# A change to a kernel

A Trainium2 kernel in Tile for eight cores. Each change is traced through the code before it is run; then its result is given, and at the end why.

## The inputs

From the reference program:

~~~python
D_MODEL = 1024
BATCH = 1
SEQ = 512
DEPTH = 1
D_SC = 512
SC_KERNEL = 3
D_POOL = 512
POOL_WINDOWS = (2, 4, 8, 16)
N_POOL_GROUPS = 4
POOL_GROUP = D_POOL // N_POOL_GROUPS
POOL_OUT_GROUP = D_MODEL // N_POOL_GROUPS
D_CONF = 512
CONF_KERNEL = 31
N_DIFF_HEADS = 4
DIFF_HEAD_DIM = 64
D_DIFF_QK = N_DIFF_HEADS * 2 * DIFF_HEAD_DIM
D_DIFF_V = N_DIFF_HEADS * 2 * DIFF_HEAD_DIM
Q_BLOCK = 128
N_BRANCHES = 4
N_IN = 3 * D_SC + D_POOL + 2 * D_CONF + 2 * D_DIFF_QK + D_DIFF_V + N_BRANCHES * D_MODEL
D_FF = 2816
FFN_KERNEL = 3
EPS = 1e-6
kernel_name = "hybrid_parallel_gated_mixers"
_first_inputs = setup_float32
_narrow_inputs = setup_float32
~~~

The reference program's inputs, by name, type and shape, before any split over the cores:

~~~text
x: bfloat16 [1, 512, 1024]
mix_norm: bfloat16 [1, 1024]
w_in: bfloat16 [1, 1024, 8704]
sc_conv: bfloat16 [1, 3, 512]
sc_out: bfloat16 [1, 512, 1024]
pool_w: bfloat16 [1, 4, 128, 256]
pool_scale: bfloat16 [1, 1024]
conf_conv: bfloat16 [1, 31, 512]
conf_conv_b: bfloat16 [1, 512]
conf_ln_g: bfloat16 [1, 512]
conf_ln_b: bfloat16 [1, 512]
conf_out: bfloat16 [1, 512, 1024]
q_norm: bfloat16 [1, 64]
k_norm: bfloat16 [1, 64]
lambda_q1: bfloat16 [1, 64]
lambda_k1: bfloat16 [1, 64]
lambda_q2: bfloat16 [1, 64]
lambda_k2: bfloat16 [1, 64]
diff_subln: bfloat16 [1, 128]
diff_out: bfloat16 [1, 512, 1024]
w_o: bfloat16 [1, 1024, 1024]
ffn_norm: bfloat16 [1, 1024]
ffn_up: bfloat16 [1, 1024, 5632]
ffn_conv: bfloat16 [1, 3, 5632]
ffn_down: bfloat16 [1, 2816, 1024]
~~~

## The kernel

This version passes the check below.

~~~python
import numpy as np
from concourse import bass, mybir
from concourse.libnrt import ArmIdentity
from concourse.kernels.custom_comms.operand import get_peer_info
BF = mybir.dt.bfloat16
FP16 = mybir.dt.float16
F32 = mybir.dt.float32
ALL = ("core_a", "core_b", "hbm")
Q4 = ("core_a", "core_b")
GROUP = [list(range(8))]
ACT = mybir.ActivationFunctionType
OP = mybir.AluOpType
EPS = 1e-6
NEG = -1e30
HALO = 32
OWN = 256
LOC = HALO + OWN
S = 512
def input_shard_spec():
    return {
        "sc_conv": (None, None, Q4),
        "sc_out": (None, None, Q4),
        "pool_w": (None, Q4, None, None),
        "pool_scale": (None, Q4),
        "conf_conv": (None, None, Q4),
        "conf_conv_b": (None, Q4),
        "conf_ln_g": (None, Q4),
        "conf_ln_b": (None, Q4),
        "conf_out": (None, None, Q4),
        "diff_out": (None, None, Q4),
        "ffn_down": (None, ALL, None),
    }
def _cores():
    return {a.logical: a.pa for a in (ArmIdentity(k, n=128) for k in range(128))}
def _bf16(a):
    import ml_dtypes
    return np.ascontiguousarray(a.astype(ml_dtypes.bfloat16))
def _halo():
    out = np.ones((2, 96, 1), np.float32)
    out[0, 0:HALO] = 0.0
    return out
def _bands():
    out = np.zeros((8, 128, 512), np.float32)
    s = np.arange(128)[:, None]
    t = np.arange(128)[None, :]
    for g, w in enumerate((2, 4, 8, 16)):
        inside = (s <= t) & (s > t - w)
        edge = inside / np.minimum(t + 1, w) - (s == t)
        inner = inside / w - (s == t)
        before = (s - 128 > t - w) / w
        for h in range(2):
            o = out[2 * g + h]
            o[:, 0:128] = inner if h else edge
            o[:, 128:256] = inner
            o[:, 256:384] = before
            if h:
                o[0:HALO, 384:512] = before[128 - HALO:]
    return out
def kernel(tc, ins, outs):
    nc = tc.nc
    pid = nc.partition_id()
    q4 = nc.snap(pid // 2)
    half = nc.snap(pid % 2)
    E = mybir.EngineType
    with tc.sbuf_pool(name="sb", bufs=1) as pool, tc.psum_pool(name="ps", bufs=7) as psum:
        with tc.manual_schedule(engines={E.PE, E.DVE, E.Activation, E.Pool, E.SP}):
            _body(tc, nc, pool, psum, ins, outs, pid, q4, half)
def _body(tc, nc, pool, psum, ins, outs, pid, q4, half):
    def sb(shape, name, dt=BF, tag=None):
        return pool.tile(shape, dt, name=name, tag=tag or name)
    def ps():
        return psum.tile([128, 512], F32, name="ps", tag="ps")
    def psb(dt=BF):
        return psum.tile([128, 1024], dt, name="psb", tag="ps")
    mm, tr = nc.tensor.matmul, nc.tensor.transpose
    V, A, P = nc.vector, nc.scalar, nc.gpsimd
    AX = mybir.AxisListType.X
    I32 = mybir.dt.int32
    ident_d = nc.inline_tensor(_bf16(np.eye(128)), name="ident_c")
    later_d = nc.inline_tensor(np.stack([np.zeros((128, 1), np.float32), np.ones((128, 1), np.float32)]), name="later_c")
    bands_d = nc.inline_tensor(_bf16(_bands()), name="bands_c")
    halo_d = nc.inline_tensor(_halo(), name="halo_c")
    xw = sb([96, 3, 1024], "xw")
    ident = sb([128, 128], "ident")
    hm = sb([96, 1], "hm", F32)
    ones_bf = sb([128, 128], "ones_bf")
    V.memset(ones_bf[:], 1.0)
    ones_row = ones_bf[:].unsqueeze(1).broadcast_to([128, 4, 128])
    junk = sb([128, 1024], "junk")
    xin = ins["x"][0]
    nc.sync.dma_start(out=xw[:, 1, :], in_=xin[bass.ds(half * 256 + 64, 96), :])
    nc.gpsimd.dma_start(out=ident[:], in_=ident_d[:, :])
    nc.scalar.dma_start(out=xw[HALO:96, 0, :], in_=xin[bass.ds(half * 256, 64), :])
    A.activation(junk[:, 0:1], ones_bf[:, 0:1], ACT.Sqrt)
    nc.sync.dma_start(out=xw[0:HALO, 0, :], in_=xin[bass.ds(half * 224, HALO), :])
    nc.scalar.dma_start(out=xw[:, 2, :], in_=xin[bass.ds(half * 256 + 160, 96), :])
    nc.scalar.dma_start(out=hm[:], in_=halo_d[bass.ds(half, 1), :, :].rearrange("o p n -> (o p) n"))
    later = sb([128, 1], "later", F32)
    nc.scalar.dma_start(out=later[:], in_=later_d[bass.ds(half, 1), :, :].rearrange("o p n -> (o p) n"))
    parB = sb([32, 128], "parB")
    V.memset(parB[:], 0.0)
    eps = sb([128, 1], "eps", F32)
    V.memset(eps[:], EPS)
    nhalf = sb([128, 2], "nhalf", F32)
    V.memset(nhalf[:], -0.5)
    qTz = sb([128, 2, 256], "qTz", FP16)
    V.memset(qTz[:], 0.0)
    parA = sb([8, 128], "parA")
    parC = sb([31, 128], "parC")
    parD = sb([10, 128], "parD")
    parK = sb([2, 128], "parK")
    fcv = sb([6, 352], "fcv")
    nc.gpsimd.dma_start(out=parC[:, :], in_=ins["conf_conv"][0])
    nc.gpsimd.dma_start(out=parA[:, :], in_=ins["mix_norm"][0].rearrange("(k p) -> k p", p=128))
    R = {n: i for i, n in enumerate(("conf_conv_b", "conf_ln_g", "conf_ln_b", "diff_subln",
                                     "lambda_q1", "lambda_k1", "lambda_q2", "lambda_k2", "sc_conv"))}
    def prow(eng, n, cols=128, c0=0, rows=1):
        src = ins[n][0] if rows > 1 else ins[n][:, :]
        return eng.dma_start(out=parB[R[n]:R[n] + rows, c0:c0 + cols], in_=src)
    for n in ("conf_conv_b", "lambda_q1", "lambda_k1", "lambda_q2", "lambda_k2"):
        prow(nc.gpsimd, n, 64 if n[0] == "l" else 128)
    chain = []
    def load(out, in_, depth=3):
        d = nc.sync.dma_start(out=out, in_=in_)
        if len(chain) >= depth:
            tc.add_manual_dep(d.ins, chain[-depth].ins.name, mybir.DependencyInfo(mybir.DependencyClass.Sync, mybir.DependencyReason.DATA), reason="pace")
        chain.append(d)
    wz_src = ins["w_in"][0][:, 0:4608].rearrange("(k p) (i q n) -> p k i q n", p=128, i=9, q=4)
    wz = sb([128, 8, 9, 128], "wz")
    slot = {"q": 0, "k": 1, "a": 2, "g": 3, "v": 4, "pool": 5, "b": 6, "c": 7, "x": 8}
    col = {"b": 0, "c": 1, "x": 2, "pool": 3, "a": 4, "g": 5, "q": 6, "k": 7, "v": 8}
    def load_z(n):
        load(out=wz[:, :, slot[n], :], in_=wz_src[:, :, col[n], bass.ds(q4, 1), :], depth=2 if n in "cxb" else 4)
    def wzt(n, k):
        return wz[:, k, slot[n], :]
    masks = sb([128, 896], "masks")
    bands = sb([128, 512], "bands")
    for n in ("q", "k", "g"):
        load_z(n)
    for d in range(2):
        nc.sync.dma_start(out=parK[0:1, 64 * d:64 * d + 64], in_=ins["q_norm"][:, :])
        nc.sync.dma_start(out=parK[1:2, 64 * d:64 * d + 64], in_=ins["k_norm"][:, :])
    for n in ("a", "v", "pool", "c"):
        load_z(n)
    load_z("x")
    load_z("b")
    wg = sb([128, 8, 4, 256], "wg")
    wg_src = ins["w_in"][0][:, 4608:8704].rearrange("(k p) (b q n) -> p k b q n", p=128, b=4, q=4)
    def load_g(b):
        for k in (0, 4):
            load(out=wg[:, k:k + 4, b, :], in_=wg_src[:, k:k + 4, b, bass.ds(q4, 1), :])
    load_g(1)
    nc.sync.dma_start(out=bands[:], in_=bands_d[bass.ds(pid, 1), :, :].rearrange("o p n -> (o p) n"))
    pw = sb([128, 256], "pw")
    nc.sync.dma_start(out=pw[:], in_=ins["pool_w"][0, 0])
    nc.sync.dma_start(out=parD[0:2, :], in_=ins["pool_scale"][0].rearrange("(a p) -> a p", p=128))
    nc.sync.dma_start(out=parD[2:10, :], in_=ins["ffn_norm"][0].rearrange("(k p) -> k p", p=128))
    fc_src = ins["ffn_conv"][0].rearrange("t (g n) -> t g n", g=2)
    wout = {}
    xo = sb([64, 1024], "xo")
    for t, (n, b) in enumerate((("sc_out", 0), ("conf_out", 2), ("diff_out", 3))):
        load_g(b)
        wout[n] = sb([128, 4, 256], n)
        load(out=wout[n][:], in_=ins[n][0].rearrange("(q p) n -> p q n", p=128))
        nc.sync.dma_start(out=fcv[2 * t:2 * t + 2, :], in_=fc_src[t, :, bass.ds(pid * 352, 352)])
    for h in range(2):
        nc.sync.dma_start(out=xo[h * 32:(h + 1) * 32, :], in_=ins["x"][0, bass.ds(pid * 32 + h * 256, 32), :])
    wo = sb([128, 8, 1024], "wo")
    wo_src = ins["w_o"][0].rearrange("(k p) n -> p k n", p=128)
    def load_wo(parts):
        for n, k in parts:
            load(out=wo[:, k:k + 4, n:n + 256], in_=wo_src[:, k:k + 4, n:n + 256], depth=3)
    wo_parts = [(n, k) for n in range(0, 1024, 256) for k in (0, 4)]
    load_wo(wo_parts[:6])
    wup = sb([128, 8, 2, 352], "wup")
    wup_src = ins["ffn_up"][0].rearrange("(k p) (g n) -> p k g n", p=128, g=2)
    FT = [(0, 128), (128, 128), (256, 96)]
    wdn = sb([128, 3, 1024], "wdn")
    def held(d, after):
        tc.add_manual_dep(d.ins, after.ins.name, mybir.DependencyInfo(mybir.DependencyClass.Sync, mybir.DependencyReason.DATA), reason="late")
    def load_wup(parts, after):
        for j, (g, k) in enumerate(parts):
            load(out=wup[:, k:k + 2, g, :], in_=wup_src[:, k:k + 2, g, bass.ds(pid * 352, 352)], depth=4)
            if j == 0 and after is not None:
                held(chain[-1], after)
    def load_wdn(after):
        for i, (o, n) in enumerate(FT):
            load(out=wdn[0:n, i, :], in_=ins["ffn_down"][0, o:o + n, :])
            if i == 0:
                held(chain[-1], after)
    stall = sb([128, 8, 4], "stall", F32)
    h2T = [sb([128, 8, 256], f"h2T{h}") for h in range(2)]
    rball = [sb([128, 256], f"rball{h}") for h in range(2)]
    gat = sb([128, 4, OWN], "gat")
    gsc = sb([128, 4, OWN], "gsc")
    gcf = sb([128, 4, OWN], "gcf")
    mrow = [sb([128, 8, 32], f"mrow{a}") for a in range(2)]
    kT = sb([128, 512], "kT", FP16)
    vpeer = sb([128, 2, 128], "vpeer")
    import contextlib
    es = contextlib.ExitStack()
    cc = es.enter_context(tc.collective(replica_groups=GROUP, shared_outs=[t[:] for t in (stall, gsc, gat, gcf, *mrow, kT, vpeer, *h2T, *rball)], sems=14))
    cores = _cores()
    def to_peer(out, in_, sem):
        for arm in tc.SwitchCoreId([mybir.EngineType.Pool], n=128):
            to = get_peer_info(arm.pa, cores[arm.logical ^ 1])
            cc.remote_dma(out, in_, remote_sem=sem, local_sem=cc.sems[8], pid=to.peer_pid, routing_id=to.peer_routing_id, dma_engine_mask=to.peer_dma_mask)
    def to_row_half(g, sem):
        for arm in tc.SwitchCoreId([mybir.EngineType.Pool], n=128):
            q = arm.logical % 8 // 2
            to = [get_peer_info(arm.pa, cores[arm.logical ^ x]) for x in (2, 4, 6)]
            free, masks_ = 0xFFFF, [0, 0, 0]
            for i, n in ((1, 4), (2, 4), (0, 8)):
                for b in range(16):
                    if n and (to[i].peer_dma_mask & free) >> b & 1:
                        masks_[i] |= 1 << b
                        free &= ~(1 << b)
                        n -= 1
                assert n == 0
            cc.remote_dma_fused([bass.RemoteDMATransfer(dma_engine_mask=m, srcs=[g[:, q, :]], dsts=[bass.Dst(g[:, q, :], rid=t.peer_routing_id, pnc=t.peer_pid, write_sem=sem.sem)])
                                 for t, m in zip(to, masks_)], local_sem=cc.sems[8])
    REP = "R p f -> S p R f"
    def rsqrt_pool(out, ssum, mul, n):
        V.tensor_scalar(out, ssum, mul, EPS, OP.mult, OP.add)
        P.tensor_tensor(out, out, nhalf[0:out.shape[0], 0:n], OP.pow)
    warm = psum.tile([128, 512], F32, name="warm", tag="warm", bufs=1)
    def warm_up(n):
        for _ in range(n):
            mm(warm[:], ones_bf[:], ones_row, start=True, stop=True)
    warm_up(8)
    ident16 = sb([128, 128], "ident16", FP16)
    V.tensor_copy(ident16[:], ident[:])
    ppA = sb([128, 8], "ppA", F32)
    wcol = sb([128, 31], "wcol")
    parps = psb()
    tr(parps[:, 0:31], parC[:, :], ident[0:31, 0:31])
    tr(parps[:, 32:40], parA[:, :], ident[0:8, 0:8])
    warm_up(3)
    dconv = sb([128, 31, 128], "dconv")
    def diag_pool(j0, n):
        P.affine_select(dconv[:, j0:j0 + n, :], wcol[:, j0:j0 + n].unsqueeze(2).broadcast_to([128, n, 128]),
                        pattern=[[0, n], [1, 128]], compare_op=OP.is_equal, fill=0.0, base=0, channel_multiplier=-1)
    ssum = sb([128, 6], "ssum", F32)
    rstd = sb([128, 3], "rstd", F32)
    junk2 = sb([128, 512], "junk2")
    diag = sb([96, 3, 96], "diag", FP16)
    hL = sb([128, 8, LOC], "hL", FP16)
    hps = [ps() for _ in range(7)] + [warm]
    def squares(t):
        A.activation(junk[0:96, 0:512], xw[:, t, 0:512], ACT.Square, scale=1.0 / 32, accum_out=ssum[0:96, t:t + 1])
        V.tensor_tensor_reduce(junk2[0:96, :], xw[:, t, 512:], xw[:, t, 512:], 1.0 / 1024, EPS, OP.mult, OP.add, ssum[0:96, 3 + t:4 + t])
    def root(t):
        A.activation(rstd[0:96, t:t + 1], ssum[0:96, t:t + 1], ACT.Sqrt, bias=ssum[0:96, 3 + t:4 + t])
    def scaled_identity(t):
        V.reciprocal(rstd[0:96, t:t + 1], rstd[0:96, t:t + 1])
        if t == 0:
            V.tensor_scalar(diag[:, t, :], ident[0:96, 0:96], rstd[0:96, t:t + 1], hm[:, 0:1], OP.mult, OP.mult)
        else:
            V.tensor_scalar(diag[:, t, :], ident[0:96, 0:96], rstd[0:96, t:t + 1], None, OP.mult)
    def transpose_own(t):
        for k in range(8):
            mm(hps[k][:, t * 96:(t + 1) * 96], xw[:, t, k * 128:(k + 1) * 128], diag[:, t, :], start=True, stop=True)
    squares(1)
    root(1)
    squares(0)
    V.tensor_copy(wcol[:], parps[:, 0:31])
    V.tensor_copy(ppA[:], parps[:, 32:40])
    scaled_identity(1)
    root(0)
    squares(2)
    scaled_identity(0)
    root(2)
    scaled_identity(2)
    for t in (1, 0, 2):
        transpose_own(t)
        if t == 1:
            for k in range(6):
                mm(hps[k][:, LOC:LOC + 128], ones_bf[:], ones_bf[:], start=True, stop=True)
    P.memset(masks[:, 256:896], 0.0)
    for c in (256, 768):
        P.affine_select(masks[:, c:c + 128], masks[:, c:c + 128], pattern=[[-1, 128]], compare_op=OP.is_ge, fill=-NEG, base=0, channel_multiplier=1)
    diag_pool(0, 16)
    diag_pool(16, 15)
    prow(nc.gpsimd, "sc_conv", rows=3)
    for n in ("diff_subln", "conf_ln_g", "conf_ln_b"):
        prow(nc.gpsimd, n)
    for k in range(8):
        if k % 2 == 0:
            V.tensor_scalar(hL[:, k, :], hps[k][:, 0:LOC], ppA[:, k:k + 1], None, OP.mult)
        else:
            A.activation(hL[:, k, :], hps[k][:, 0:LOC], ACT.Copy, scale=ppA[:, k:k + 1])
    for c in (0, 384):
        V.tensor_scalar(masks[:, c:c + 256], later[:].broadcast_to([128, 256]), NEG, -NEG, OP.mult, OP.add)
    kq = ps()
    for t in range(2):
        for k in range(8):
            mm(kq[:, t * 256:(t + 1) * 256], hL[:, k, HALO + t * 128:HALO + (t + 1) * 128],
               wz[:, k, 0:2, :].rearrange("p a b -> p (a b)"), start=k == 0, stop=k == 7)
    ksq = sb([128, 512], "ksq")
    kss = sb([128, 8], "kss", F32)
    krs = sb([128, 8], "krs", F32)
    A.activation(junk[:, 0:1], ones_bf[:, 0:1], ACT.Tanh)
    A.activation(ksq[:], kq[:], ACT.Square)
    V.tensor_reduce(kss[:], ksq[:].rearrange("p (t d) -> p t d", d=64), AX, OP.add)
    aps, gps = ps(), ps()
    NC_ = OWN + 30
    for k in range(8):
        mm(gps[:, 0:NC_], wzt("g", k), hL[:, k, 2:LOC], start=k == 0, stop=k == 7)
    kgps = psb()
    tr(kgps[:, 0:2], parK[:], ident[0:2, 0:2])
    for k in range(8):
        mm(aps[:, 0:NC_], wzt("a", k), hL[:, k, 2:LOC], start=k == 0, stop=k == 7)
    th = sb([128, NC_], "th")
    A.activation(th[:], gps[:, 0:NC_], ACT.Tanh, scale=0.5)
    xv = sb([128, 8], "nx", F32)
    y = sb([128, 8], "ny", F32)
    t_ = sb([128, 8], "nt", F32)
    kqn = sb([128, 512], "kqn", FP16)
    yg = sb([128, NC_], "yg")
    kgc = sb([128, 2], "kgc", F32)
    kg = sb([128, 1], "kg", F32)
    V.tensor_scalar(xv[:], kss[:], 1.0 / 64, EPS, OP.mult, OP.add)
    V.tensor_scalar(t_[:].bitcast(I32), xv[:].bitcast(I32), 1, None, OP.logical_shift_right)
    V.tensor_scalar(y[:].bitcast(I32), t_[:].bitcast(I32), -1.0, float(0x5F3759DF), OP.mult, OP.add)
    NIT = 3
    for it in range(NIT):
        V.tensor_tensor(t_[:], y[:], y[:], OP.mult)
        V.scalar_tensor_tensor(t_[:], t_[:], -0.5, xv[:], OP.mult, OP.mult)
        V.scalar_tensor_tensor(krs[:] if it == NIT - 1 else y[:], t_[:], 1.5, y[:], OP.add, OP.mult)
        if it == 1:
            V.tensor_copy(kgc[:], kgps[:, 0:2])
    V.tensor_scalar(kg[:], kgc[:, 0:1], kgc[:, 1:2], -0.125, OP.mult, OP.mult)
    V.tensor_tensor(kqn[:].rearrange("p (t d) -> p t d", d=64), kq[:].rearrange("p (t d) -> p t d", d=64),
                    krs[:].unsqueeze(2).broadcast_to([128, 8, 64]), OP.mult)
    V.scalar_tensor_tensor(yg[:], th[:], 1.0, aps[:, 0:NC_], OP.add, OP.mult)
    vz = sb([128, 2, 2, 128], "vz")
    def vz_rows(i):
        v_ = ps()
        for t in range(2):
            for k in range(8):
                mm(v_[:, t * 128:t * 128 + 128], hL[:, k, HALO + t * 128:HALO + (t + 1) * 128], wz[:, k, 4 + i, :], start=k == 0, stop=k == 7)
        A.copy(vz[:, i, :, :], v_[:, 0:256].rearrange("p (t n) -> p t n", t=2))
    vz_rows(0)
    to_peer(vpeer[:], vz[:, 0, :, :], cc.sems[6])
    vz_rows(1)
    ktp = psb(FP16)
    for i in range(4):
        tr(ktp[:, i * 128:(i + 1) * 128], kqn[:, i * 128:(i + 1) * 128], ident16[:])
    cps = ps()
    for j in range(16):
        mm(cps[:, 0:OWN], dconv[:, j, :], yg[:, j:j + OWN], start=j == 0, stop=False)
    ktv = ktp[:, 0:512].rearrange("p (t qk n) -> p t qk n", t=2, qk=2)
    V.tensor_scalar(kT[:, 256:512].rearrange("p (t n) -> p t n", t=2), ktv[:, :, 1, :], kg[:, 0:1], None, OP.mult)
    V.tensor_copy(qTz[0:64, 0, :].rearrange("p (t n) -> p t n", t=2), ktv[0:64, :, 0, :])
    V.tensor_copy(qTz[64:128, 1, :].rearrange("p (t n) -> p t n", t=2), ktv[64:128, :, 0, :])
    to_peer(kT[:, 0:256], kT[:, 256:512], cc.sems[5])
    for j in range(16, 31):
        mm(cps[:, 0:OWN], dconv[:, j, :], yg[:, j:j + OWN], start=False, stop=j == 30)
    pp = sb([128, 32], "pp", F32)
    parps = psb()
    tr(parps[:, 0:32], parB[:], ident[0:32, 0:32])
    V.tensor_copy(pp[:], parps[:, 0:32])
    def par(n, i=0, p=128):
        return pp[0:p, R[n] + i:R[n] + i + 1]
    lp = sb([64, 2], "lp")
    V.tensor_tensor(lp[:, 0:1], par("lambda_q1", p=64), par("lambda_k1", p=64), OP.mult)
    V.tensor_tensor(lp[:, 1:2], par("lambda_q2", p=64), par("lambda_k2", p=64), OP.mult)
    yc2 = sb([128, 2 * OWN], "yc2")
    A.activation(yc2[:, 0:OWN], cps[:, 0:OWN], ACT.Identity, bias=par("conf_conv_b"), scale=0.5)
    A.activation(yc2[:, OWN:], yc2[:, 0:OWN], ACT.Square)
    def own(g):
        return g[:, bass.ds(q4, 1), :].rearrange("p o f -> p (o f)")
    ccps, cxps, cbps = ps(), ps(), ps()
    def sc_mm(p_, n, lo):
        for k in range(8):
            mm(p_[:, 0:LOC - lo], wzt(n, k), hL[:, k, lo:LOC], start=k == 0, stop=k == 7)
    sc_mm(ccps, "c", 30)
    c_sb = sb([128, 258], "c_sb")
    A.copy(c_sb[:], ccps[:, 0:258])
    lps = ps()
    mm(lps[:, 0:2], ones_bf[0:64, 0:128], lp[:], start=True, stop=True)
    le = sb([128, 2], "le", F32)
    A.activation(le[:], lps[:, 0:2], ACT.Exp)
    nlam = sb([128, 1], "nlam", F32)
    V.tensor_scalar(nlam[:], le[:, 1:2], le[:, 0:1], -0.2, OP.subtract, OP.add)
    hzp = ps()
    for k in range(8):
        mm(hzp[0:HALO, 0:128], hL[:, k, 0:HALO], wzt("pool", k), start=k == 0, stop=k == 7)
    zph = sb([HALO, 128], "zph")
    A.copy(zph[:], hzp[0:HALO, 0:128])
    stp = lps
    for i in range(4):
        mm(stp[:, 4 + i:5 + i], yc2[:, i * 128:(i + 1) * 128], ones_bf[:, 0:1], start=True, stop=True)
    st = sb([128, 4], "st", F32)
    V.tensor_copy(st[:], stp[:, 4:8])
    cc.wait_inc(cc.sems[5], 16, acquire=[kT[:, 0:256]])
    cc.remote_dma_broadcast_einops(stall[:], st[:], local_sem=cc.sems[8], remote_sem=cc.sems[0], repeat=REP)
    sc_mm(cxps, "x", 30)
    tiles = ((0, 384), (1, 512))
    rl = sb([128, 4], "rl", F32)
    lsum = sb([128, 4], "lsum", F32)
    nmx = sb([128, 4], "nmx", F32)
    p_t = []
    for t, nk in tiles:
        for m in range(2):
            i = t * 2 + m
            sps = ps()
            mm(sps[:, 0:nk], qTz[:, m, t * 128:(t + 1) * 128], kT[:, 0:nk], start=True, stop=True)
            ns = sb([128, nk], f"ns{i}", F32)
            V.tensor_tensor_reduce(ns[:], masks[:, t * 384:t * 384 + nk], sps[:, 0:nk], 1.0, 3.0e38, OP.add, OP.min, nmx[:, i:i + 1])
            p = sb([128, nk], f"p{i}")
            A.activation(p[:], ns[:], ACT.Exp, bias=nmx[:, i:i + 1], scale=-1.0, accum_out=lsum[:, i:i + 1])
            p_t.append(p)
    a_sb = []
    def softmax_out(t, nk):
        V.reciprocal(rl[:, 2 * t:2 * t + 2], lsum[:, 2 * t:2 * t + 2])
        a1 = sb([128, nk], f"a1{t}")
        V.tensor_scalar(a1[:], p_t[2 * t][:], rl[:, 2 * t:2 * t + 1], None, OP.mult)
        a2 = sb([128, nk], f"a2{t}")
        V.tensor_scalar(a2[:], p_t[2 * t + 1][:], rl[:, 2 * t + 1:2 * t + 2], nlam[:, 0:1], OP.mult, OP.mult)
        a = sb([128, nk], f"a{t}")
        V.tensor_tensor(a[:], a1[:], a2[:], OP.add)
        a_sb.append(a)
    softmax_out(*tiles[0])
    softmax_out(*tiles[1])
    cc.wait_inc(cc.sems[6], 16, acquire=[vpeer[:]])
    cc.wait_inc(cc.sems[0], 16, acquire=[stall[:]])
    sc_mm(cbps, "b", 32)
    tot = sb([128, 4], "tot", F32)
    V.tensor_reduce(tot[:], stall[:].rearrange("p (q h) f -> p h f q", h=2)[:, bass.ds(half, 1), :, :], AX, OP.add)
    mv = sb([128, 6], "mv", F32)
    V.tensor_scalar(mv[:, 0:2], tot[:, 0:2], 1.0 / 512, None, OP.mult)
    V.tensor_tensor(mv[:, 2:4], mv[:, 0:2], mv[:, 0:2], OP.mult)
    V.scalar_tensor_tensor(mv[:, 2:4], tot[:, 2:4], 1.0 / 512, mv[:, 2:4], OP.mult, OP.subtract)
    rsqrt_pool(mv[:, 4:6], mv[:, 2:4], 1.0, 2)
    cx = sb([128, 258], "cx")
    V.tensor_tensor(cx[:], c_sb[:], cxps[:, 0:258], OP.mult)
    sc1 = sb([128, OWN], "sc1")
    V.tensor_scalar(sc1[:], cx[:, 2:258], par("sc_conv", 2), None, OP.mult)
    V.scalar_tensor_tensor(mv[:, 2:4], mv[:, 0:2], -1.0, mv[:, 4:6], OP.mult, OP.mult)
    dg = sb([128, 4, 128], "dg")
    for i in range(2):
        V.tensor_scalar(dg[:, i, :], ident[:], mv[:, 4 + i:5 + i], None, OP.mult)
        V.tensor_scalar(dg[:, 2 + i, :], ident[:], mv[:, 2 + i:3 + i], None, OP.mult)
    V.scalar_tensor_tensor(sc1[:], cx[:, 1:257], par("sc_conv", 1), sc1[:], OP.mult, OP.add)
    V.scalar_tensor_tensor(sc1[:], cx[:, 0:256], par("sc_conv", 0), sc1[:], OP.mult, OP.add)
    V.tensor_tensor(own(gsc), sc1[:], cbps[:, 0:OWN], OP.mult)
    to_row_half(gsc, cc.sems[1])
    sg = sb([128, 1], "sg", F32)
    V.tensor_scalar(sg[:], par("diff_subln"), 0.8, None, OP.mult)
    hgb = sb([128, 2], "hgb", F32)
    V.tensor_scalar(hgb[:], pp[:, R["conf_ln_g"]:R["conf_ln_g"] + 2], 0.5, None, OP.mult)
    def gate_mm(b, cols=(0, 1), gp=None):
        gp = gp or ps()
        for a in cols:
            for k in range(8):
                mm(gp[:, a * 256:(a + 1) * 256], wg[:, k, b, a * 128:(a + 1) * 128], hL[:, k, HALO:], start=k == 0, stop=k == 7)
        return gp
    tg = {}
    def gate_act(b, gp):
        t = sb([128, S], f"gt{b}")
        tg[b] = t
        return A.activation(t[:], gp[:], ACT.Tanh, scale=0.5)
    g1 = gate_mm(1)
    gate_act(1, g1)
    atps = []
    g0 = None
    for t, nk in tiles:
        atp = psb()
        for j in range(nk // 128):
            tr(atp[:, j * 128:(j + 1) * 128], a_sb[t][:, j * 128:(j + 1) * 128], ident[:])
        atps.append(atp)
        g0 = gate_mm(0, (t,), g0)
    aT = []
    for t, nk in tiles:
        at = sb([128, nk], f"aT{t}")
        A.copy(at[:], atps[t][:, 0:nk])
        aT.append(at)
    ops = ps()
    for t, nk in tiles:
        for j in range(nk // 128):
            mm(ops[:, t * 128:(t + 1) * 128], aT[t][:, j * 128:(j + 1) * 128], vpeer[:, j, :] if j < 2 else vz[:, 0, j - 2, :], start=j == 0, stop=j == nk // 128 - 1)
    mps = ps()
    mm(mps[:], ones_bf[:, 0:128], dg[:].rearrange("p a b -> p (a b)"), start=True, stop=True)
    oss = sb([128, 2], "oss", F32)
    ors = sb([128, 2], "ors", F32)
    ojk = sb([128, 128], "ojk")
    for t in range(2):
        A.activation(ojk[:], ops[:, t * 128:(t + 1) * 128], ACT.Square, accum_out=oss[:, t:t + 1])
    gate_act(0, g0)
    rsqrt_pool(ors[:], oss[:], 1.0 / 128, 2)
    ycn = sb([128, OWN], "ycn")
    V.tensor_tensor(ycn[:], yc2[:, 0:OWN], mps[:, 0:OWN], OP.mult)
    V.tensor_tensor(ycn[:], ycn[:], mps[:, OWN:], OP.add)
    on = sb([128, 2, 128], "on")
    for t in range(2):
        V.tensor_scalar(on[:, t, :], ops[:, t * 128:(t + 1) * 128], ors[:, t:t + 1], None, OP.mult)
    yt = sb([128, OWN], "yt")
    A.activation(yt[:], ycn[:], ACT.Tanh, bias=hgb[:, 1:2], scale=hgb[:, 0:1])
    ya = sb([128, OWN], "ya")
    V.tensor_scalar(ya[:], ycn[:], hgb[:, 0:1], hgb[:, 1:2], OP.mult, OP.add)
    gcf_i = V.scalar_tensor_tensor(own(gcf), yt[:], 1.0, ya[:], OP.add, OP.mult)
    to_row_half(gcf, cc.sems[3])
    pps = ps()
    mm(pps[:, 0:128], vz[:, 1, 0, :], bands[:, 0:128], start=True, stop=False)
    mm(pps[:, 0:128], zph[:], bands[0:HALO, 384:512], start=False, stop=True)
    mm(pps[:, 128:256], vz[:, 1, 1, :], bands[:, 128:256], start=True, stop=False)
    mm(pps[:, 128:256], vz[:, 1, 0, :], bands[:, 256:384], start=False, stop=True)
    g2 = gate_mm(2)
    gate_act(2, g2)
    upl = sb([128, OWN], "upl")
    A.copy(upl[:], pps[:, 0:256])
    ppD = sb([128, 16], "ppD", F32)
    fcw = sb([128, 3, 8], "fcw", F32)
    V.memset(fcw[:], 0.0)
    parps = psb()
    tr(parps[:, 0:10], parD[:], ident[0:10, 0:10])
    for i, (o, n) in enumerate(FT):
        tr(parps[0:n, 16 + i * 8:16 + i * 8 + 6], fcv[:, o:o + n], ident[0:6, 0:6])
    V.tensor_copy(ppD[:, 0:10], parps[:, 0:10])
    tpl = sb([128, S], "tpl")
    for a in range(2):
        V.tensor_scalar(tpl[:, a * 256:(a + 1) * 256], tg[1][:, a * 256:(a + 1) * 256], 1.0, ppD[:, a:a + 1], OP.add, OP.mult)
    g3 = gate_mm(3, (0,))
    otp = psb()
    for t in range(2):
        tr(otp[:, t * 128:(t + 1) * 128], on[:, t, :], ident[:])
    gate_mm(3, (1,), g3)
    uat_i = A.activation(own(gat), otp[:, 0:OWN], ACT.Copy, scale=sg[:, 0:1])
    for n, after in ((6, gcf_i), (7, uat_i)):
        load_wo(wo_parts[n:n + 1])
        held(chain[-1], after)
    load_wup([(g, k) for k in (0, 2) for g in range(2)], None)
    gate_act(3, g3)
    to_row_half(gat, cc.sems[2])
    for i, g in ((3, gcf), (1, gsc), (2, gat)):
        cc.wait_inc(cc.sems[i], 16, acquire=[g[:]])
    merged = sb([128, S], "merged")
    yps = ps()
    for a in range(2):
        mm(yps[:, a * 256:(a + 1) * 256], pw[:, a * 128:(a + 1) * 128], upl[:], start=True, stop=True)
    V.tensor_tensor(merged[:], tpl[:], yps[:], OP.mult)
    xTo = sb([128, 512], "xTo")
    xtp = psb()
    for k in range(8):
        tr(xtp[:, k * 64:(k + 1) * 64], xo[:, k * 128:(k + 1) * 128], ident[0:64, 0:64])
    A.copy(xTo[:], xtp[:, 0:512])
    mb = [sb([128, S], f"mb{i}") for i in range(3)]
    branches = ((2, "conf_out", gcf), (0, "sc_out", gsc), (3, "diff_out", gat))
    A.activation(junk[:, 0:1], ones_bf[:, 0:1], ACT.Sqrt)
    def gated(i, a):
        b, n, g = branches[i]
        yps = ps()
        c = slice(a * 256, a * 256 + 256)
        for k in range(4):
            mm(yps[:, 0:256], wout[n][:, k, a * 128:(a + 1) * 128], g[:, k, :], start=k == 0, stop=k == 3)
        V.scalar_tensor_tensor(mb[i][:, c], tg[b][:, c], 1.0, yps[:, 0:256], OP.add, OP.mult)
    def add(i, a):
        c = slice(a * 256, a * 256 + 256)
        return V.tensor_tensor(merged[:, c], merged[:, c], mb[i][:, c], OP.add)
    for a in range(2):
        gated(0, a)
        gated(1, a)
        add(0, a)
        gated(2, a)
        add(1, a)
        merged_i = add(2, a)
        cc.remote_dma_broadcast_einops(mrow[a][:], merged[:, a * 256:a * 256 + 256], local_sem=cc.sems[8], remote_sem=cc.sems[4 + 3 * a], rearrange="R p (S f) -> S p R f")
        load_wup([(g, 4 + 2 * a) for g in range(2)], merged_i)
    warm_up(1)
    for a in range(2):
        cc.wait_inc(cc.sems[4 + 3 * a], 16, acquire=[mrow[a][:]])
    V.tensor_copy(fcw[:, 0:2, 0:6], parps[:, 16:32].rearrange("p (a b) -> p a b", b=8)[:, :, 0:6])
    V.tensor_copy(fcw[0:96, 2, 0:6], parps[0:96, 32:38])
    fch = sb([128, 3, 8], "fch", F32)
    V.tensor_scalar(fch[:], fcw[:], 0.5, None, OP.mult)
    x1 = sb([128, 512], "x1")
    x1s = [sb([128, 8, 32], f"x1s{h}") for h in range(2)]
    x1g = [sb([128, 8, 32], f"x1g{h}") for h in range(2)]
    rbo = [sb([128, 32], f"rbo{h}") for h in range(2)]
    std = sb([128, 64], "std", F32)
    def by_half(t, h):
        return t.rearrange("p (k h f) -> p h k f", h=2, f=32)[:, h]
    sps = ps()
    part = [[ps(), ps()] for _ in range(2)]
    xr = sb([128, 512], "xr", F32)
    def wo_mm(i, a):
        for n in range(4):
            for k in range(4):
                mm(part[i][a][:, n * 64:(n + 1) * 64], wo[:, 2 * k + a, (4 * i + n) * 128:(4 * i + n + 1) * 128], mrow[a][:, 2 * k:2 * k + 2, :], start=k == 0, stop=k == 3)
    for i in range(2):
        wo_mm(i, 0)
        c = slice(i * 256, i * 256 + 256)
        V.scalar_tensor_tensor(xr[:, c], part[i][0][:, 0:256], 0.5, xTo[:, c], OP.mult, OP.add)
    for i in range(2):
        wo_mm(i, 1)
    def x1_part(h, i):
        c = slice(i * 256, i * 256 + 256)
        V.scalar_tensor_tensor(by_half(x1[:, c], h), by_half(part[i][1][:, 0:256], h), 0.5, by_half(xr[:, c], h), OP.mult, OP.add)
    def x1g_part(h, lo, hi, sem):
        V.tensor_tensor(x1g[h][:, lo:hi], by_half(x1[:], h)[:, lo:hi], ppD[:, 2 + lo:2 + hi].unsqueeze(2).broadcast_to([128, hi - lo, 32]), OP.mult)
        if sem is not None:
            to_all_rows(h, lo, hi, sem)
    def to_all_rows(h, lo, hi, sem):
        cc.remote_dma_broadcast_einops(h2T[h][:, lo:hi], x1g[h][:, lo:hi], local_sem=cc.sems[8], remote_sem=cc.sems[sem], repeat="R p k f -> S p k (R f)")
    def norm_factor(h):
        c = slice(h * 32, h * 32 + 32)
        for n in range(8):
            mm(sps[:, c], ones_bf[:, 0:128], x1s[h][:, n, :], start=n == 0, stop=n == 7)
        A.activation(std[:, c], sps[:, c], ACT.Sqrt, bias=eps[:, 0:1], scale=1.0 / 1024)
        with nc.allow_low_precision(reason="the root is in float32, only the factor is rounded to bf16"):
            i = V.reciprocal(rbo[h][:], std[:, c])
        cc.remote_dma_broadcast_einops(rball[h][:], rbo[h][:], local_sem=cc.sems[8], remote_sem=cc.sems[11 + h], repeat="R p f -> S p (R f)")
        return i
    for i in range(2):
        x1_part(0, i)
        x1g_part(0, 4 * i, 4 * i + 4, 9 + i)
    A.activation(x1s[0][:], by_half(x1[:], 0), ACT.Square)
    x1_part(1, 0)
    x1_part(1, 1)
    A.activation(x1s[1][:], by_half(x1[:], 1), ACT.Square)
    warm_up(2)
    norm_factor(0)
    x1g_part(1, 0, 8, 13)
    warm_up(1)
    load_wdn(norm_factor(1))
    A.activation(junk[:, 0:1], ones_bf[:, 0:1], ACT.Tanh)
    for m, t in ((9, h2T[0][:, 0:4]), (10, h2T[0][:, 4:8]), (11, rball[0][:]), (13, h2T[1][:]), (12, rball[1][:])):
        cc.wait_inc(cc.sems[m], 16, acquire=[t])
    cc.wait_inc(cc.sems[8], 80 + 8 * P.remote_dma_broadcast_local_sem_inc, acquire_for_writing=[st[:], merged[:], gsc[:], gat[:], gcf[:], kT[:, 256:512], vz[:, 0, :, :], x1g[0][:], x1g[1][:], rbo[0][:], rbo[1][:]], block_collective=True)
    es.close()
    late = sb([128, 9216], "late", tag="wz")
    h2 = late[:, 0:8 * 514].rearrange("p (k t) -> p k t", k=8)
    pieces = [(0, 0, 4), (0, 4, 4), (1, 0, 4), (1, 4, 2), (1, 6, 2)]
    NP = len(pieces)
    rc = [sb([128, 8, nb, 32], f"rc{q}") for q, (h, b0, nb) in enumerate(pieces)]
    resw = [sb([32, 8192], f"res{h}", tag=("wg", "wo")[h]) for h in range(2)]
    res = [resw[h][:, b0 * 1024:(b0 + nb) * 1024].rearrange("p (r c) -> p r c", r=8) for h, b0, nb in pieces]
    es = contextlib.ExitStack()
    cc = es.enter_context(tc.collective(replica_groups=GROUP, shared_outs=[t[:] for t in rc + resw], sems=2 * NP + 1))
    V.memset(h2[:, :, 0:2], 0.0)
    def norm_rows(h):
        for k in range(8):
            eng = V if h == 0 or k > 5 else P
            eng.tensor_tensor(h2[:, k, 2 + h * 256:258 + h * 256].rearrange("p (r f) -> p r f", r=8), h2T[h][:, k, :].rearrange("p (r f) -> p r f", r=8),
                              rball[h][:].rearrange("p (r f) -> p r f", r=8), OP.mult)
    act = [sb([128, 3, 256], f"act{h}") for h in range(2)]
    u0 = sb([128, 2, 258], "u0")
    V.memset(u0[:, :, 0:2], 0.0)
    def up_mm(i, h):
        o, n = FT[i]
        u = [ps(), ps()]
        raw = (i, h) == (0, 0)
        for g, k in [(g, k) for k in range(8) for g in range(2)] if raw else [(g, k) for g in range(2) for k in range(8)]:
            rhs = h2T[0][:, k, :] if raw else h2[:, k, h * 256:h * 256 + 258]
            mm(u[g][0:n, 0:256 if raw else 258], wup[:, k, g, o:o + n], rhs, start=k == 0, stop=k == 7)
        if not raw:
            return [u[g][0:n, 0:258] for g in range(2)]
        norm_rows(0)
        for g in range(2):
            V.tensor_tensor(u0[0:n, g, 2:].rearrange("p (r f) -> p r f", f=32), u[g][0:n, 0:256].rearrange("p (r f) -> p r f", f=32),
                            rball[0][0:n].rearrange("p (r f) -> p r f", r=8), OP.mult)
        return [u0[0:n, g, :] for g in range(2)]
    order = [(i, h) for h in range(2) for i in range(3)]
    live = {}
    x1r = sb([128, 2, 256], "x1r")
    def value(j, tap, start=False):
        i, h = order[j]
        n, v, src = FT[i][1], live[j]["v"], live[j]["u"][0]
        if tap == 2:
            A.activation(v[0:n, :], src[:, 2:258], ACT.Copy, scale=fch[0:n, i, 4:5])
        else:
            V.scalar_tensor_tensor(v[0:n, :], src[:, tap:tap + 256], fch[0:n, i, 2 * tap:2 * tap + 1], v[0:n, :], OP.mult, OP.add)
    def gates(j):
        i, h = order[j]
        n, src = FT[i][1], live[j]["u"][1]
        for tap in (2, 0, 1):
            A.activation(live[j][tap][0:n, :], src[:, tap:tap + 256], ACT.Copy, scale=fcw[0:n, i, 2 * tap + 1:2 * tap + 2])
    def gate_add(j, tap):
        n, w = FT[order[j][0]][1], live[j][2]
        V.tensor_tensor(w[0:n, :], w[0:n, :], live[j][tap][0:n, :], OP.add)
    def tanh_of(j):
        n = FT[order[j][0]][1]
        A.activation(live[j]["t"][0:n, :], live[j]["v"][0:n, :], ACT.Tanh)
    def glu(j):
        i, h = order[j]
        n, t, v = FT[i][1], live[j]["t"], live[j]["v"]
        V.scalar_tensor_tensor(t[0:n, :], t[0:n, :], 1.0, v[0:n, :], OP.add, OP.mult)
    def product(j, eng):
        i, h = order[j]
        n = FT[i][1]
        eng.tensor_tensor(act[h][0:n, i, :], live[j]["t"][0:n, :], live[j][2][0:n, :], OP.mult)
    last = len(order) - 1
    for j, (i, h) in enumerate(order):
        live[j] = {m: sb([128, 256], f"c{m}{i}{h}", tag=f"c{m}{i}") for m in ("v", "t", 0, 1, 2)}
        live[j]["u"] = up_mm(i, h)
        value(j, 2)
        if j:
            tanh_of(j - 1)
            gate_add(j - 1, 0)
        gates(j)
        value(j, 1)
        if j:
            gate_add(j - 1, 1)
        if j == last:
            value(j, 0)
            glu(j - 1)
        elif j:
            glu(j - 1)
            value(j, 0)
        else:
            value(j, 0)
            norm_rows(1)
            for h_ in range(2):
                P.tensor_copy(x1r[:, h_, :].rearrange("p (k f) -> p k f", f=32), by_half(x1[:], h_))
        if j:
            product(j - 1, P)
    tanh_of(last)
    gate_add(last, 0)
    gate_add(last, 1)
    glu(last)
    product(last, V)
    dn = [late[:, 4128 + h * 2048 + b0 * 256:4128 + h * 2048 + (b0 + nb) * 256].rearrange("p (a n) -> p a n", a=nb) for h, b0, nb in pieces]
    def down_mm(q):
        h, b0, nb = pieces[q]
        dps = []
        per = nb // 2
        for b in range(2):
            dp = ps()
            for a in range(per):
                n8 = b0 + b * per + a
                for i, (o, n) in enumerate(FT):
                    mm(dp[:, a * 256:(a + 1) * 256], wdn[0:n, i, n8 * 128:(n8 + 1) * 128], act[h][0:n, i, :], start=i == 0, stop=i == 2)
            dps.append(dp)
        per *= 256
        o = dn[q].rearrange("p a n -> p (a n)")
        A.copy(o[:, 0:per], dps[0][:, 0:per])
        V.tensor_copy(o[:, per:], dps[1][:, 0:per])
        cc.remote_dma_broadcast_einops(rc[q][:], dn[q], local_sem=cc.sems[2 * NP], remote_sem=cc.sems[q], rearrange="R p a (S f) -> S p R a f")
    out_v = outs[0][0].rearrange("(h r f) n -> h f r n", h=2, r=8)
    fo = {}
    def part_rows(q):
        h, b0, nb = pieces[q]
        cc.wait_inc(cc.sems[q], 16, acquire=[rc[q][:]])
        op = ps()
        c = nb * 32
        mm(op[0:c, 0:128], x1r[:, h, b0 * 32:(b0 + nb) * 32], ident[:], start=True, stop=False)
        for r in range(8):
            mm(op[0:c, 0:128], rc[q][:, r, :, :].rearrange("p a f -> p (a f)"), ident[:], start=False, stop=r == 7)
        fo[q] = sb([c, 128], f"fo{q}")
        (V.tensor_copy if q % 2 == 0 else A.copy)(fo[q][:], op[0:c, 0:128])
        for arm in tc.SwitchCoreId([mybir.EngineType.Pool], n=128):
            r = arm.logical % 8
            to = get_peer_info(arm.pa, cores[arm.logical - r])
            engines = [b for b in range(16) if to.peer_dma_mask >> b & 1][:8]
            cc.remote_dma_fused([bass.RemoteDMATransfer(dma_engine_mask=sum(1 << b for b in engines[a::nb]), srcs=[fo[q][a * 32:(a + 1) * 32, :]],
                                                        dsts=[bass.Dst(res[q][:, r, a * 128:(a + 1) * 128], rid=to.peer_routing_id, pnc=to.peer_pid, write_sem=cc.sems[NP + q].sem)])
                                 for a in range(nb)], local_sem=cc.sems[2 * NP])
    def store(q):
        h, b0, nb = pieces[q]
        cc.wait_inc(cc.sems[NP + q], 64, acquire=[res[q]])
        eng = nc.sync if q % 2 == 0 else nc.scalar
        eng.dma_start(out=out_v[h][:, :, b0 * 128:(b0 + nb) * 128], in_=res[q])
    for q in range(4):
        down_mm(q)
    part_rows(0)
    down_mm(4)
    for q in range(1, NP):
        part_rows(q)
    cc.wait_inc(cc.sems[2 * NP], (8 + P.remote_dma_broadcast_local_sem_inc) * NP, acquire_for_writing=dn + [f[:] for f in fo.values()], block_collective=True)
    with tc.If(pid == 0):
        for q in range(NP):
            store(q)
    es.close()
~~~

## The check

Each version is built for the chip and then run in the instruction-level simulator with its race detector on. The run must end, and the outputs must be finite and agree with the reference within bounds. A version can fail by a data race, a semaphore race, a deadlock, NaN or inf, wrong values, a read of memory that it has not written, or a refusal by the build. The simulator fills memory that was never written with NaN and refuses most reads of bytes that still belong to an earlier tile. Tile gives a tile its slot at its first write; tiles of one tag take their slots in the order in which the code first writes them, while other ready work may be reordered; a deadlock over slots is found when the kernel is built.

## Change 1, to the kernel above

~~~diff
--- before.py
+++ after.py
@@ -279,8 +279,9 @@
     P.memset(masks[:, 256:896], 0.0)
     for c in (256, 768):
         P.affine_select(masks[:, c:c + 128], masks[:, c:c + 128], pattern=[[-1, 128]], compare_op=OP.is_ge, fill=-NEG, base=0, channel_multiplier=1)
-    diag_pool(0, 16)
-    diag_pool(16, 15)
+    DT = 7
+    diag_pool(DT, 12)
+    diag_pool(DT + 12, 12)
     prow(nc.gpsimd, "sc_conv", rows=3)
     for n in ("diff_subln", "conf_ln_g", "conf_ln_b"):
         prow(nc.gpsimd, n)
@@ -291,6 +292,8 @@
             A.activation(hL[:, k, :], hps[k][:, 0:LOC], ACT.Copy, scale=ppA[:, k:k + 1])
     for c in (0, 384):
         V.tensor_scalar(masks[:, c:c + 256], later[:].broadcast_to([128, 256]), NEG, -NEG, OP.mult, OP.add)
+    wc32 = sb([128, DT], "wc32", F32)
+    V.tensor_copy(wc32[:], wcol[:, 0:DT])
     kq = ps()
     for t in range(2):
         for k in range(8):
@@ -347,15 +350,25 @@
     for i in range(4):
         tr(ktp[:, i * 128:(i + 1) * 128], kqn[:, i * 128:(i + 1) * 128], ident16[:])
     cps = ps()
-    for j in range(16):
-        mm(cps[:, 0:OWN], dconv[:, j, :], yg[:, j:j + OWN], start=j == 0, stop=False)
+    for j in range(DT, 19):
+        mm(cps[:, 0:OWN], dconv[:, j, :], yg[:, j:j + OWN], start=j == DT, stop=False)
     ktv = ktp[:, 0:512].rearrange("p (t qk n) -> p t qk n", t=2, qk=2)
     V.tensor_scalar(kT[:, 256:512].rearrange("p (t n) -> p t n", t=2), ktv[:, :, 1, :], kg[:, 0:1], None, OP.mult)
     V.tensor_copy(qTz[0:64, 0, :].rearrange("p (t n) -> p t n", t=2), ktv[0:64, :, 0, :])
     V.tensor_copy(qTz[64:128, 1, :].rearrange("p (t n) -> p t n", t=2), ktv[64:128, :, 0, :])
     to_peer(kT[:, 0:256], kT[:, 256:512], cc.sems[5])
-    for j in range(16, 31):
-        mm(cps[:, 0:OWN], dconv[:, j, :], yg[:, j:j + OWN], start=False, stop=j == 30)
+    acc = [sb([128, OWN], f"acc{i}", F32) for i in range(2)]
+    accb = sb([128, 2, OWN], "accb")
+    for j in range(DT):
+        src, w, i = yg[:, j:j + OWN], wc32[:, j:j + 1], j % 2
+        if j < 2:
+            V.tensor_scalar(acc[i][:], src, w, None, OP.mult)
+        else:
+            V.scalar_tensor_tensor(accb[:, i, :] if j >= DT - 2 else acc[i][:], src, w, acc[i][:], OP.mult, OP.add)
+    for j in range(19, 31):
+        mm(cps[:, 0:OWN], dconv[:, j, :], yg[:, j:j + OWN], start=False, stop=False)
+    for i in range(2):
+        mm(cps[:, 0:OWN], ident[:], accb[:, 1 - i, :], start=False, stop=i == 1)
     pp = sb([128, 32], "pp", F32)
     parps = psb()
     tr(parps[:, 0:32], parB[:], ident[0:32, 0:32])
@@ -612,20 +625,29 @@
             i = V.reciprocal(rbo[h][:], std[:, c])
         cc.remote_dma_broadcast_einops(rball[h][:], rbo[h][:], local_sem=cc.sems[8], remote_sem=cc.sems[11 + h], repeat="R p f -> S p (R f)")
         return i
+    def raw_mm(ks):
+        for k in ks:
+            for g in range(2):
+                mm(raw0[g][:, 0:256], wup[:, k, g, 0:128], h2T[0][:, k, :], start=k == 0, stop=k == 7)
     for i in range(2):
         x1_part(0, i)
         x1g_part(0, 4 * i, 4 * i + 4, 9 + i)
     A.activation(x1s[0][:], by_half(x1[:], 0), ACT.Square)
     x1_part(1, 0)
     x1_part(1, 1)
+    warm_up(2)
+    cc.wait_inc(cc.sems[9], 16, acquire=[h2T[0][:, 0:4]])
+    norm_factor(0)
     A.activation(x1s[1][:], by_half(x1[:], 1), ACT.Square)
-    warm_up(2)
-    norm_factor(0)
+    warm_up(1)
+    raw0 = [ps(), ps()]
+    raw_mm(range(4))
+    cc.wait_inc(cc.sems[10], 16, acquire=[h2T[0][:, 4:8]])
     x1g_part(1, 0, 8, 13)
-    warm_up(1)
     load_wdn(norm_factor(1))
     A.activation(junk[:, 0:1], ones_bf[:, 0:1], ACT.Tanh)
-    for m, t in ((9, h2T[0][:, 0:4]), (10, h2T[0][:, 4:8]), (11, rball[0][:]), (13, h2T[1][:]), (12, rball[1][:])):
+    raw_mm(range(4, 8))
+    for m, t in ((11, rball[0][:]), (13, h2T[1][:]), (12, rball[1][:])):
         cc.wait_inc(cc.sems[m], 16, acquire=[t])
     cc.wait_inc(cc.sems[8], 80 + 8 * P.remote_dma_broadcast_local_sem_inc, acquire_for_writing=[st[:], merged[:], gsc[:], gat[:], gcf[:], kT[:, 256:512], vz[:, 0, :, :], x1g[0][:], x1g[1][:], rbo[0][:], rbo[1][:]], block_collective=True)
     es.close()
@@ -649,11 +671,10 @@
     V.memset(u0[:, :, 0:2], 0.0)
     def up_mm(i, h):
         o, n = FT[i]
-        u = [ps(), ps()]
         raw = (i, h) == (0, 0)
-        for g, k in [(g, k) for k in range(8) for g in range(2)] if raw else [(g, k) for g in range(2) for k in range(8)]:
-            rhs = h2T[0][:, k, :] if raw else h2[:, k, h * 256:h * 256 + 258]
-            mm(u[g][0:n, 0:256 if raw else 258], wup[:, k, g, o:o + n], rhs, start=k == 0, stop=k == 7)
+        u = raw0 if raw else [ps(), ps()]
+        for g, k in [] if raw else [(g, k) for k in range(8) for g in range(2)] if (i, h) == (1, 0) else [(g, k) for g in range(2) for k in range(8)]:
+            mm(u[g][0:n, 0:258], wup[:, k, g, o:o + n], h2[:, k, h * 256:h * 256 + 258], start=k == 0, stop=k == 7)
         if not raw:
             return [u[g][0:n, 0:258] for g in range(2)]
         norm_rows(0)
~~~

### Trace

1. The hunks in order.
 - Diag hunk: `DT = 7`, with `diag_pool(7, 12)` and `diag_pool(19, 12)` writing `dconv` rows 7..30.
 - `wc32`: a new [128,7] F32 tile, copied from `wcol`.
 - Conv hunk: taps 7..18 and 19..30 stay on `cps`. Taps 0..6 go to `acc` (two F32 [128,256]) and `accb` (bf16 [128,2,256]), and two identity matmuls add them.
 - Norm hunk: `raw_mm`, `raw0` (two tiles of tag `ps`), waits on `sems[9]` and `sems[10]` moved earlier, `norm_factor(0)` ahead of the second Square, `x1g_part(1, 0, 8, 13)` behind `raw_mm(range(4))`, both `warm_up` lines moved.
 - `up_mm` hunk: the (0,0) trip uses `raw0`; trip (1,0) becomes k-major.

2. Does any matmul read a `dconv` row that is no longer written? The Pool writes 7..18 and 19..30. The PE reads `range(DT, 19)` and `range(19, 31)`. Rows 0..6 have neither writer nor reader. `wcol` holds 31 columns, written by `V.tensor_copy(wcol[:], parps[:, 0:31])` well before both the diag calls and `wc32`.

3. The tap loop by hand.
 - j=0: `acc[0] = yg[0:256]*w0`. j=1: the same into `acc[1]`.
 - j=2 and j=4 add into `acc[0]`; j=3 adds into `acc[1]`.
 - j=5 (i=1, 5 >= 5): `accb[:,1,:] = yg*w5 + acc[1]`. j=6 (i=0): `accb[:,0,:] = yg*w6 + acc[0]`.
 - Every tap 0..6 occurs once, and both `accb` halves are written before the PE reads `accb[:, 1 - i, :]` (1, then 0).
 
 The last window is j=30, columns 30..285 of `NC_` = 286, unchanged.

4. Operand legality there. The scalar is F32 [128,1]. `src` is bf16 at byte offset 2j, and the Trainium skill on SBUF allows a bf16 operand at any 2-byte multiple. All inputs are in SBUF starting at partition 0, so no two inputs start in different quadrants. Mixed bf16 and F32 inputs convert to fp32 inside the engine. The bf16 output is a plain elementwise result, not an accumulator output; the kernel already writes bf16 this way from fp32 inputs, as in `x1_part`. The matmul takes `ident` and `accb`, both bf16.

5. The `cps` accumulation. `start=j == DT` fires on the first matmul, j=7. None of the others starts, and `stop=i == 1` ends on the final identity matmul. No other tile shares that bank while it is open, since each tag slot is one bank. Could the wait for `accb` close a cycle? The Vector queue before it holds `kT` and `qTz`, which need `ktp`, transposed on the PE before `cps`. The taps need only `yg` and `wc32`, both Vector results. Nothing there depends on a later PE instruction.

6. Values. The two partial sums are rounded to bf16 once each and then summed in fp32 PSUM. `yc2` rounds the whole to bf16 anyway, so the added error is of the same small order. The 0.5 scale still covers every tap, because taps 0..6 use the same unhalved `yg`.

7. Space. The growth is 2048 + 1024 + 32 bytes per partition. Adding the printed tiles by tag (largest: `wz` 18432, `wg` and `wo` 16384 each, `wup` 11264, `h2T` 8192, `rc` 8192, `dconv` 7936, `c*` 7680) gives about 192,500 bytes before and 195,600 after. The limit is about 208 KiB, leaving some 17 KB spare.

8. PSUM slots in the norm hunk: are seven enough? First writes run part[0][0], part[1][0], part[0][1], part[1][1], `sps`, raw0[0], raw0[1]. That is exactly seven live, with `warm` in its own bank. The earlier holders (the `gated` outputs) are all read by Vector before `merged` is sent. The next pair, for `up_mm(1,0)`, can take `part` slots, whose last readers are the `x1_part` calls. Those calls depend on nothing in `raw_mm`. No slot cycle forms.

9. Can moving the wait on 9 ahead of the send on 11 deadlock across cores? Suppose the wait holds the Pool queue. Every core issues `x1g_part(0, 0, 4, 9)` and `x1g_part(0, 4, 8, 10)` earlier in code order. Those depend on `mrow` and `x1`, not on 9..13. Hence 9 and 10 reach 16 on every core. `norm_factor(0)`, `x1g_part(1, 0, 8, 13)` and `norm_factor(1)` then send 11, 13 and 12, whose waits follow all sends. If the wait also stalls the PE at `raw_mm(range(4))`, the senders of 9 are already past that need.

10. Semaphore values: 9 and 10 are each raised by one broadcast type only and waited on once at 16. The set 9, 10, 11, 13, 12 is still waited on in full. Send count is unchanged, so `80 + 8 * P.remote_dma_broadcast_local_sem_inc` on `sems[8]` still matches.

11. Could the first four k-tiles race with incoming data? `raw_mm(range(4))` reads `h2T[0][:, 0..3, :]` after `acquire=[h2T[0][:, 0:4]]`. The transfer possibly still in flight writes k 4..7, disjoint bytes. `raw_mm(range(4, 8))` follows the acquire of `4:8`. Peers write `h2T[0]` only through these two sends.

12. Does `wup` arrive? Parts (g,0), (g,2), (g,4), (g,6) cover k 0..7 and both g. The last is held on `merged_i` of a=1, before the new matmuls. The `wdn` load, held on `norm_factor(1)`, follows them on the SP queue. Thus `raw_mm` never waits behind it. This closes that cycle.

13. `raw0` groups: start at k=0, stop at k=7, per g in its own bank, interrupted only by `sps` and `warm` in other banks. The `norm_factor(1)` first matmul clears bits in `sps` only; its h=0 columns are already complete and keep their data. The result covers `0:128` of `wup`, equal to FT[0], and `u0` reads `0:256`, all written.

14. `norm_factor(0)` now runs before the second Square. `x1s[0]` is written earlier by its own Square, `std` and `rbo` are per half, and Vector's reciprocal waits on Scalar and PE work that does not need `x1g[1]`. The (1,0) trip in k-major order opens two groups in two separate banks, and its `h2` input is written by `norm_rows(0)` in trip (0,0). `raw0` and `raw_mm` are bound in `_body` before `up_mm` runs.

15. Weighing: no fault was found. The riskiest new access is the PE reading `h2T[0]` mid-collective, closed by `cc.wait_inc(cc.sems[9], 16, acquire=[h2T[0][:, 0:4]])` and its partner on 10. The next riskiest is the exact fit of seven PSUM slots. The internals of `wait_inc` are not printed. The forecast is a pass.

Verdict before the run: it passes the check (chance of passing: 88 in 100).

### Result

The version passed the check.

## Why change 1 passed

A near version failed with a data race:

~~~text
concourse.bass_interp.WorkerRaceCondition: Worker process crashed during simulation: 1 (exit code 1), 2 (exit code 1), 3 (exit code 1), 4 (exit code 1), 5 (exit code 1), 6 (exit code 1), 7 (exit code 1), 8 (exit code 1)
Worker 1 raised bass_rust.RaceCondition: Multi-core race on h2T0_228: prior op issued by core 0, current op issued by core 0 (detected on core 0)
READ(h2T0_228) without proper synchronization with prior op WRITE(h2T0_228) that updates collective_9_88 to 2, but this READ only waited on collective_9_88 >= 0.
[cut]
~~~

From that version to this one:

~~~diff
--- before.py
+++ after.py
@@ -637,14 +637,16 @@
     x1_part(1, 1)
     warm_up(2)
+    cc.wait_inc(cc.sems[9], 16, acquire=[h2T[0][:, 0:4]])
     norm_factor(0)
     A.activation(x1s[1][:], by_half(x1[:], 1), ACT.Square)
-    x1g_part(1, 0, 8, 13)
     warm_up(1)
     raw0 = [ps(), ps()]
     raw_mm(range(4))
+    cc.wait_inc(cc.sems[10], 16, acquire=[h2T[0][:, 4:8]])
+    x1g_part(1, 0, 8, 13)
     load_wdn(norm_factor(1))
     A.activation(junk[:, 0:1], ones_bf[:, 0:1], ACT.Tanh)
     raw_mm(range(4, 8))
-    for m, t in ((9, h2T[0][:, 0:4]), (10, h2T[0][:, 4:8]), (11, rball[0][:]), (13, h2T[1][:]), (12, rball[1][:])):
+    for m, t in ((11, rball[0][:]), (13, h2T[1][:]), (12, rball[1][:])):
         cc.wait_inc(cc.sems[m], 16, acquire=[t])
     cc.wait_inc(cc.sems[8], 80 + 8 * P.remote_dma_broadcast_local_sem_inc, acquire_for_writing=[st[:], merged[:], gsc[:], gat[:], gcf[:], kT[:, 256:512], vz[:, 0, :, :], x1g[0][:], x1g[1][:], rbo[0][:], rbo[1][:]], block_collective=True)
~~~

The place most likely to break was the PE's early read of `h2T[0]`, a buffer that all eight cores push into. The settled rule is that `wait_inc` executes nothing here. It makes this core's later accesses to its `acquire=` buffers wait for the count. Its position before the read therefore decides the case.

`cc.wait_inc(cc.sems[9], 16, acquire=[h2T[0][:, 0:4]])` stands before `raw_mm(range(4))`, and the wait on 10 stands before `raw_mm(range(4, 8))`. The sends that write the two slices are `x1g_part(0, 4 * i, 4 * i + 4, 9 + i)`. Each is a `repeat=` push, so eight senders adding 2 each give 16.

In the near version both declarations came in the loop after both `raw_mm` calls. The message reports a READ of `h2T0_228` that "only waited on collective_9_88 >= 0" against a write taking that semaphore to 2. The access is likely the first `raw_mm(range(4))`, since the message names no instruction. That run shows what the wait on 9 prevents. Removing only the wait on 10 is not run.

In the original kernel the waits stood before `up_mm`, which protected the same reads.

On a chip. No chip run of this version is shown, and a pass in the simulator leaves that open.

The trace in hindsight. The forecast was right, and step 11 decided it: each half is read after its own acquire, and the near version's message shows the need for it on semaphore 9.

Step 8 is false in "exactly seven live" and in "whose last readers are the x1_part calls". `part[0][0]` and `part[1][0]` are last read by the `xr` line. The `sps` matmuls need `x1s[0]`, hence `xr`, so at most five of the seven are live when `raw0` is first written on the in-order PE. Step 15's "exact fit of seven PSUM slots" falls with it. Step 8's "The earlier holders (the `gated` outputs) are all read by Vector before `merged` is sent" is false too: it leaves out `xtp`, which Scalar reads, and `parps`, whose `fcw` copies stand after the `merged` sends. Those copies precede the `xr` line on Vector, so the slot is still free in time.

Step 13 is false in naming `warm` as an interruption: no `warm_up` stands between the two `raw_mm` calls, only the `sps` matmuls of `norm_factor(1)`.

Step 14's "its `h2` input is written by `norm_rows(0)`" leaves out columns 0 and 1, which `V.memset(h2[:, :, 0:2], 0.0)` writes.

Step 9 guessed at a queue hold; these waits hold no engine. The pass settles its deadlock doubt in the simulator.

To carry over. When a read of a remotely written buffer is moved earlier in a collective, check that the `wait_inc` naming exactly that slice in `acquire=` already stands above the read, and that its count matches the pushes into it.
